# Two-layer hybrid backbone with SwiGLU FFNs, bidirectional SSD and pooling mixers

A Trainium2 kernel in Tile, and a series of changes to it. Each change is traced through the code, then its result is given.

The kernel keeps the residual stream transposed in eight SBUF tiles `XH`, context columns first and latent columns after, and runs layer 0 (FFN, SSD, FFN) and layer 1 (FFN, pooling, FFN) on it. Weights arrive by `nc.sync` DMA, and all but those of `ada` and `adan` are split by `wsplit` into high and low `F32R` parts; for the split ones TensorE accumulates three products per term in PSUM, while ScalarE, VectorE and GpSimd do activations, modulation and decays. The SSD section works on four head groups through generators whose steps are interleaved by the strings `PLAN0` and `PLAN`. All semaphores and slot releases come from the access history of the pool tiles. Pools are stacked in SBUF, each tile rounded up to a multiple of 32 bytes per partition, and the Trainium skill's page "SBUF — State Buffer" leaves at most 208 KiB per partition for them: 224 KiB less 16 KiB of DMA scratch.

## The inputs

The reference program's inputs, by name, type and shape:

~~~text
x: float32 [1, 256, 1024]
c: float32 [1, 1024]
ctx: float32 [1, 256, 1024]
c_ctx: float32 [1024]
ada_w: float32 [2, 1024, 9216]
ada_b: float32 [2, 9216]
norm_g: float32 [2, 3, 1024]
ffn_w_gate: float32 [2, 2, 1024, 2816]
ffn_w_up: float32 [2, 2, 1024, 2816]
ffn_w_down: float32 [2, 2, 2816, 1024]
ssd_w_in: float32 [1, 1024, 5184]
ssd_conv_w: float32 [1, 5, 3072]
ssd_conv_b: float32 [1, 3072]
ssd_a_log: float32 [1, 2, 32]
ssd_dt_bias: float32 [1, 2, 32]
ssd_d: float32 [1, 32]
ssd_norm_g: float32 [1, 2048]
ssd_w_out: float32 [1, 2048, 1024]
pool_w: float32 [1, 4, 256, 256]
pool_b: float32 [1, 4, 256]
pool_scale: float32 [1, 1024]
hy_w_in: float32 [0, 1024, 3072]
hy_conv_w: float32 [0, 3, 3072]
hy_conv_b: float32 [0, 3072]
hy_filt_w1: float32 [0, 33, 64]
hy_filt_b1: float32 [0, 64]
hy_filt_w2: float32 [0, 64, 64]
hy_filt_b2: float32 [0, 64]
hy_filt_w3: float32 [0, 64, 4096]
hy_filt_freq: float32 [0, 2, 64]
hy_bias: float32 [0, 2, 1024]
hy_w_out: float32 [0, 1024, 1024]
final_g: float32 [1024]
~~~

## The kernel

This version passes the check below.

~~~python
from collections import deque
from contextlib import ExitStack
import concourse.bass as bass
import concourse.tile as tile
from concourse import mybir
from concourse._compat import with_exitstack
F32 = mybir.dt.float32
F32R = mybir.dt.float32r
BF16 = mybir.dt.bfloat16
AF = mybir.ActivationFunctionType
ALU = mybir.AluOpType
P = 128
D = 1024
KD = D // P
F = 2816
NF = F // P
S = 256
NG = 4
HG = 8
HD = 64
EPS = 1e-6
C_NG = 0
C_FG = C_NG + 48
C_AB = C_FG + 8
C_CW = C_AB + 144
C_CB = C_CW + 120
C_PB = C_CB + 24
C_PS = C_PB + 8
C_DTB = C_PS + 8
C_ALOG = C_DTB + 1
C_DSK = C_ALOG + 64
C_CT = C_DSK + 32
C_END = C_CT + 16
LAT = slice(S, 2 * S)
PSUM_BANKS = {"a": 4, "b": 2, "c": 2}
PLAN0 = "AAAEAEEAEEEAEEEADAA"
PLAN = "BABAOBAOBEAEEOBEEEAOBEEEDABBABBAO"
@with_exitstack
def tile_hybrid_backbone(
    ctx: ExitStack,
    tc: tile.TileContext,
    hxT: bass.AP,
    cvec: bass.AP,
    pack: bass.AP,
    cst: bass.AP,
    pmat: bass.AP,
    gnorm: bass.AP,
    ada: bass.AP,
    adan: bass.AP,
    wgu: bass.AP,
    wd: bass.AP,
    win: bass.AP,
    wz: bass.AP,
    wout: bass.AP,
    poolw: bass.AP,
    outT: bass.AP,
):
    nc = tc.nc
    v, sc, pe, gp = nc.vector, nc.scalar, nc.tensor, nc.gpsimd
    const = ctx.enter_context(tc.tile_pool(name="const", bufs=1))
    xres = ctx.enter_context(tc.tile_pool(name="xres", bufs=1))
    wp = ctx.enter_context(tc.tile_pool(name="wp", bufs=4))
    tp = ctx.enter_context(tc.tile_pool(name="tp", bufs=2))
    small = ctx.enter_context(tc.tile_pool(name="small", bufs=4))
    stu = ctx.enter_context(ExitStack())
    upool = [stu.enter_context(tc.tile_pool(name="u0", bufs=1))]
    ps = ctx.enter_context(tc.tile_pool(name="ps", bufs=8, space=bass.MemoryType.PSUM))
    dram = ctx.enter_context(tc.tile_pool(name="dram", bufs=1, space=bass.MemoryType.DRAM))
    def bank(nm, tag):
        return ps.tile([P, 512], F32, tag=f"ps{tag}", name=nm, bufs=PSUM_BANKS[tag])
    def tmp(nm, tag, n=512):
        return tp.tile([P, 512], F32, tag=f"t{tag}", name=nm)[:, 0:n]
    def f32(ap):
        return ap.bitcast(F32)
    pk = const.tile([P, C_END], F32, name="pk")
    nc.sync.dma_start(pk, pack)
    cb2 = [const.tile([P, D], F32, name=f"cb{i}") for i in range(2)]
    XH = [xres.tile([P, 2 * S], F32, name=f"x{d}") for d in range(KD)]
    for d in range(KD):
        nc.sync.dma_start(XH[d], hxT[d * P : (d + 1) * P, :])
    cs = const.tile([P, 4 * P], F32, name="cs")
    nc.sync.dma_start(cs, cst)
    for i in range(2):
        nc.sync.dma_start(cb2[i], cvec[i : i + 1, :].to_broadcast([P, D]))
    X = [t[:, LAT] for t in XH]
    ident, tri = cs[:, 0:P], [cs[:, P : 2 * P], cs[:, 2 * P : 3 * P]]
    ones = cs[:, 3 * P : 4 * P]
    epsc = const.tile([P, 1], F32, name="epsc")
    v.memset(epsc, EPS)
    mhalf = const.tile([P, 4], F32, name="mhalf")
    v.memset(mhalf, -0.5)
    def col(c0, i=0):
        return pk[:, c0 + i : c0 + i + 1]
    M = [const.tile([P, 72, 2], F32, name=f"m{l}") for l in range(2)]
    def ada_tile(l, part, d, who):
        t = part * KD + d
        w = adap[-1].tile([P, D], F32, tag="adaw", name="adaw")
        nc.sync.dma_start(w, ada[l, t])
        for i in who:
            junk = tp.tile([P, D], BF16, tag="td", name="junk")
            v.scalar_tensor_tensor(
                junk, w, 1.0, cb2[i], op0=ALU.mult, op1=ALU.mult, accum_out=M[l][:, t, i : i + 1]
            )
    jobs, adap, pace = deque(), [], [0.0, 0.0]
    def ada_later(l, parts, who):
        for part in parts:
            for d in range(KD):
                jobs.append((l, part, d, who))
    def ada_some():
        pace[1] += pace[0]
        while pace[1] >= 1 and jobs:
            pace[1] -= 1
            ada_tile(*jobs.popleft())
    def ada_need(l, part):
        while any(j[:2] == (l, part) for j in jobs):
            ada_tile(*jobs.popleft())
    def mcol(l, i, part, nm):
        ada_need(l, part)
        o = const.tile([P, KD], F32, name=nm)
        a = part * KD
        b0 = C_AB + 72 * l + a
        v.tensor_tensor(o, M[l][:, a : a + KD, i], pk[:, b0 : b0 + KD], op=ALU.add)
        return o
    def scale_cols(l, i, sub, nm):
        s = mcol(l, i, 3 * sub + 1, nm + "s")
        o = const.tile([P, KD], F32, name=nm + "a")
        g0 = C_NG + (3 * l + sub) * KD
        v.scalar_tensor_tensor(o, s, 1.0, pk[:, g0 : g0 + KD], op0=ALU.add, op1=ALU.mult)
        return o
    def gate_cols(l, i, sub, factor, nm):
        m = mcol(l, i, 3 * sub + 2, nm + "m")
        if factor == 1.0:
            return m
        o = const.tile([P, KD], F32, name=nm + "g")
        v.tensor_scalar(o, m, factor, None, op0=ALU.mult)
        return o
    rings = [wp] * 4
    def wsplit(src, n=D):
        pool = rings.pop(0)
        rings.append(pool)
        r = pool.tile([P, D], F32, tag="raw", name="raw")
        nc.sync.dma_start(r[:, 0:n], src)
        hi = pool.tile([P, D], F32R, tag="hi", name="hi")
        sc.activation(hi[:, 0:n], r[:, 0:n], AF.Copy)
        lo = pool.tile([P, D], F32R, tag="lo", name="lo")
        v.tensor_tensor(lo[:, 0:n], r[:, 0:n], f32(hi[:, 0:n]), op=ALU.subtract)
        return hi, lo
    def mm3(out, wh, wl, xh, xl, start, stop):
        pe.matmul(out, wh, xh, start=start, stop=False)
        pe.matmul(out, wl, xh, start=False, stop=False)
        pe.matmul(out, wh, xl, start=False, stop=stop)
    def prod(o, w, k, u, tok):
        c = slice(k * P, (k + 1) * P)
        mm3(o, w[0][:, c], w[1][:, c], u[0][k][:, tok], u[1][k][:, tok], k == 0, k == KD - 1)
    class Norm:
        def __init__(self, T):
            self.T, self.acc, self.n = T, None, 0
        def add(self, x):
            if self.n == 0:
                self.acc = tp.tile([P, 512], F32, tag="nacc", name="nacc", bufs=1)[:, 0 : self.T]
                sc.activation(self.acc, x, AF.Square)
            else:
                q = tmp("nsq", "c", self.T)
                sc.activation(q, x, AF.Square)
                v.tensor_tensor(self.acc, self.acc, q, op=ALU.add)
            self.n += 1
        def finish(self):
            n = self.T // P
            p1 = bank("nst", "c")
            for j in range(n):
                pe.matmul(p1[:, j : j + 1], self.acc[:, j * P : (j + 1) * P], ones[:, 0:1], start=True, stop=True)
            ms = small.tile([P, 4], F32, tag="ms", name="ms")[:, 0:n]
            sc.activation(ms, p1[:, 0:n], AF.Identity, scale=1.0 / D, bias=epsc)
            r = small.tile([P, 4], F32, tag="rs", name="rs")[:, 0:n]
            gp.tensor_tensor(r, ms, mhalf[:, 0:n], op=ALU.pow)
            p2 = bank("nbc", "c")
            for j in range(n):
                pe.matmul(
                    p2[:, j * P : (j + 1) * P], r[:, j : j + 1].to_broadcast([P, P]), ident, start=True, stop=True
                )
            return p2[:, 0 : self.T]
    def modulate(d, x, rstd, ab, u):
        n = x.shape[-1]
        t = tmp("mt", "a", n)
        v.tensor_tensor(t, x, rstd, op=ALU.mult)
        w = tmp("mu", "b", n)
        for tok, a, b in ab:
            sc.activation(u[0][d][:, tok], t[:, tok], AF.Identity, scale=a, bias=b)
            gp.tensor_scalar(w[:, tok], t[:, tok], a, b, op0=ALU.mult, op1=ALU.add)
        v.tensor_tensor(u[1][d], w, f32(u[0][d]), op=ALU.subtract)
    def utiles(T):
        uh = [upool[0].tile([P, T], F32R, name=f"uh{d}", tag=f"uh{d}") for d in range(KD)]
        ul = [upool[0].tile([P, T], F32R, name=f"ul{d}", tag=f"ul{d}") for d in range(KD)]
        return uh, ul
    ALL = slice(0, 2 * S)
    ONE = slice(0, S)
    def swiglu(l, s, T, u, blocks, hid, nh, done, early):
        tok = slice(0, T)
        starts = [sum(blocks[:i]) for i in range(len(blocks))]
        hh, hl = {}, {}
        def gateup(f):
            if f in early:
                pt = early.pop(f)
            else:
                pt = []
                for w in range(2):
                    ws = wsplit(wgu[l, s, w, f])
                    o = bank("gu", "a")[:, tok]
                    for k in range(KD):
                        prod(o, ws, k, u, tok)
                    pt.append(o)
                    ada_some()
            sg = tmp("sg", "a", T)
            sc.activation(sg, pt[0], AF.Silu)
            h = tmp("hf", "b", T)
            v.tensor_tensor(h, sg, pt[1], op=ALU.mult)
            a = hid.tile([P, T], F32R, tag="hh", name="hh", bufs=nh)
            sc.activation(a, h, AF.Copy)
            b = hid.tile([P, T], F32R, tag="hl", name="hl", bufs=nh)
            v.tensor_tensor(b, h, f32(a), op=ALU.subtract)
            hh[f], hl[f] = a, b
        for bi, n in enumerate(blocks):
            f0 = starts[bi]
            for f in range(f0, f0 + n):
                if f not in hh:
                    gateup(f)
            if f0 + n < NF:
                gateup(f0 + n)
            for d in range(KD):
                o = bank("dn", "b")[:, tok]
                for i0 in range(0, n, 8):
                    m = min(8, n - i0)
                    wh, wl = wsplit(wd[l, s, d][:, (f0 + i0) * P : (f0 + i0 + m) * P], m * P)
                    for i in range(m):
                        c = slice(i * P, (i + 1) * P)
                        f = f0 + i0 + i
                        mm3(o, wh[:, c], wl[:, c], hh[f], hl[f], i0 + i == 0, i0 + i == n - 1)
                    ada_some()
                done(d, o, f0 + n == NF)
    def axpy(x, p, g):
        v.scalar_tensor_tensor(x, p, g, x, op0=ALU.mult, op1=ALU.add)
    def c1(t, d):
        return t[:, d : d + 1]
    u = utiles(2 * S)
    with ExitStack() as st:
        hid = st.enter_context(tc.tile_pool(name="fh0", bufs=1))
        adap.append(st.enter_context(tc.tile_pool(name="ada0", bufs=3)))
        wp0 = st.enter_context(tc.tile_pool(name="wp0", bufs=2))
        rings.extend([wp0] * 2)
        nrm = Norm(2 * S)
        for d in range(KD):
            nrm.add(XH[d])
        for i in range(2):
            sc.activation(cb2[i], cb2[i], AF.Silu)
        cT = const.tile([P, KD, 2], F32, name="cT")
        sc.activation(cT, pk[:, C_CT : C_CT + 16].rearrange("p (k i) -> p k i", i=2), AF.Silu)
        rstd = nrm.finish()
        sb1 = const.tile([P, KD], F32, name="sb1")
        v.tensor_scalar(sb1, pk[:, C_AB + KD : C_AB + 2 * KD], 1.0, None, op0=ALU.add)
        a00 = const.tile([P, KD, 2], F32, name="a00")
        b00 = const.tile([P, KD, 2], F32, name="b00")
        pm = bank("pm", "c")
        ws, outs = [], []
        for d in range(KD):
            w = wp.tile([P, D], F32, tag="raw", name="adan")
            nc.sync.dma_start(w, adan[d])
            for k in range(KD):
                pe.matmul(pm[:, 2 * d : 2 * d + 2], w[:, k * P : (k + 1) * P], cT[:, k, :], start=k == 0, stop=k == KD - 1)
            ada_tile(0, 0, d, (0, 1))
            v.tensor_scalar(
                a00[:, d, :], pm[:, 2 * d : 2 * d + 2], sb1[:, d : d + 1], pk[:, C_NG + d : C_NG + d + 1],
                op0=ALU.add, op1=ALU.mult,
            )
            v.tensor_scalar(b00[:, d, :], M[0][:, d, :], col(C_AB, d), None, op0=ALU.add)
            if d < 6:
                ws.append(wsplit(wgu[0, 0, d % 2, d // 2]))
                outs.append(bank("gu", "a" if d < 4 else "b"))
            modulate(
                d, XH[d], rstd,
                [(ONE, a00[:, d, 1:2], b00[:, d, 1:2]), (LAT, a00[:, d, 0:1], b00[:, d, 0:1])], u,
            )
            if d < 6:
                for k in range(d + 1):
                    prod(outs[d], ws[d], k, u, ALL)
            for b in range(min(d, 6)):
                prod(outs[b], ws[b], d, u, ALL)
        early = {f: outs[2 * f : 2 * f + 2] for f in range(3)}
        ada_later(0, (2, 3, 4), (0, 1))
        ada_later(0, (5, 6, 7, 8), (0,))
        ada_later(1, (0, 1, 2), (0,))
        pace[0] = 80 / 60
        nrm = Norm(2 * S)
        gates = []
        def done(d, o, last):
            if not gates:
                gates.extend([gate_cols(0, 1, 0, 0.5, "g00c"), gate_cols(0, 0, 0, 0.5, "g00x")])
            axpy(XH[d][:, ONE], o[:, ONE], c1(gates[0], d))
            axpy(X[d], o[:, LAT], c1(gates[1], d))
            if last:
                nrm.add(XH[d])
        swiglu(0, 0, 2 * S, u, (8, 8, 6), hid, 9, done, early)
        assert not jobs
    rings[:] = [wp] * 4
    with ExitStack() as st:
        scp = st.enter_context(tc.tile_pool(name="scp", bufs=1))
        sd = st.enter_context(tc.tile_pool(name="sd", bufs=2))
        rstd = nrm.finish()
        u = utiles(2 * S)
        a = [scale_cols(0, i, 1, f"a01{i}") for i in range(2)]
        b = [mcol(0, i, 3, f"b01{i}") for i in range(2)]
        m5 = gate_cols(0, 0, 1, 1.0, "g01x")
        hw = scp.tile([P, 144], F32, name="hw")
        v.tensor_scalar(hw, pk[:, C_CW : C_CW + 144], 0.5, None, op0=ALU.mult)
        for d in range(KD):
            modulate(d, XH[d], rstd, [(ONE, c1(a[1], d), c1(b[1], d)), (LAT, c1(a[0], d), c1(b[0], d))], u)
        def inproj(t, lat_only=False):
            ws = wsplit(win[t])
            tok = LAT if lat_only else ALL
            o = bank("ip", "a")[:, tok]
            for k in range(KD):
                prod(o, ws, k, u, tok)
            return o
        def inproj_many(ts):
            ws = [wsplit(win[t]) for t in ts]
            os_ = [bank("ip", "a") for t in ts]
            for k in range(KD):
                for w, o in zip(ws, os_):
                    prod(o, w, k, u, ALL)
            return os_
        def conv(o, t, out):
            n = o.shape[-1]
            ov = o.rearrange("p (s t) -> p s t", t=S)
            a = tp.tile([P, 512], F32, tag="ca", name="ca", bufs=2)[:, 0:n]
            avw = a.rearrange("p (s t) -> p s t", t=S)
            sc.activation(a, o, AF.Identity, scale=hw[:, 5 * t + 2 : 5 * t + 3], bias=hw[:, 120 + t : 121 + t])
            for k in (0, 1, 3, 4):
                off = k - 2
                lo, hi = max(0, -off), S - max(0, off)
                v.scalar_tensor_tensor(
                    avw[:, :, lo:hi], ov[:, :, lo + off : hi + off], hw[:, 5 * t + k : 5 * t + k + 1],
                    avw[:, :, lo:hi], op0=ALU.mult, op1=ALU.add,
                )
            th = tmp("cth", "d", n)
            sc.activation(th, a, AF.Tanh)
            v.scalar_tensor_tensor(out, th, 1.0, a, op0=ALU.add, op1=ALU.mult)
        def tokens_first(src, dst):
            pt = bank("ptr", "b")
            for j in range(4):
                pe.transpose(pt[:, j * P : (j + 1) * P], src[:, j * P : (j + 1) * P], ident)
            sc.activation(dst, pt.rearrange("p (j c) -> p j c", c=P), AF.Copy)
        def bc8(ap):
            return ap.unsqueeze(2).to_broadcast([P, HG, HD])
        def h8(ap):
            return ap.rearrange("p (h x) -> p h x", x=HD)
        def stage_a(g, ready, A):
            order = [16 + g, 4 * g, 20 + g, 4 * g + 1, 4 * g + 2, 4 * g + 3]
            A["Bt"] = sd.tile([P, 4, P], F32, tag="Bt", name="Bt")
            A["xt"] = sd.tile([P, 4, 512], F32, tag="xt", name="xt")
            wait = []
            def flush():
                for src, dst in wait:
                    tokens_first(src, dst)
                wait.clear()
            for t in order:
                lat_only = t == 20 + g
                o = ready.pop(t) if t in ready else inproj(t, lat_only)
                flush()
                if lat_only:
                    A["CT"] = XH[6 + g % 2][:, ONE]
                    conv(o, t, A["CT"])
                elif t == 16 + g:
                    A["BT"] = sd.tile([P, 512], F32, tag="BT", name="BT")
                    conv(o, t, A["BT"])
                    wait.append((A["BT"], A["Bt"]))
                else:
                    q = t - 4 * g
                    xs = sd.tile([P, 512], F32, tag="xs", name="xs")
                    conv(o, t, xs)
                    wait.append((xs, A["xt"][:, :, q * P : (q + 1) * P]))
                yield
            flush()
            yield
        def decays(g, EM):
            for d in range(2):
                h0 = 32 * d + HG * g
                em = sd.tile([P, HG, 2, P], F32, tag="em", name="em")
                src = acd[h0 : h0 + HG, :].rearrange("h t -> (h t)").unsqueeze(0).to_broadcast([P, HG * S])
                nc.sync.dma_start(em.rearrange("p h j t -> p (h j t)"), src)
                EM.append(em)
            yield
            for d in range(2):
                for h in range(HG):
                    e = EM[d][:, h]
                    hc = 32 * d + HG * g + h
                    for j in range(2):
                        gp.tensor_scalar(
                            e[:, j, :], e[:, j, :], ac[:, 2 + j, hc : hc + 1], 0.0, op0=ALU.subtract, op1=ALU.min
                        )
                    if h % 2:
                        e = EM[d][:, h - 1 : h + 1]
                        sc.activation(e, e, AF.Exp)
                        yield
        def decays_cb(g, A, EM):
            BT, CT = A["BT"], A["CT"]
            pcb = bank("pcb", "b")
            for j in range(2):
                pe.matmul(
                    pcb[:, j * P : (j + 1) * P], BT[:, S + j * P : S + (j + 1) * P], CT[:, j * P : (j + 1) * P],
                    start=True, stop=True,
                )
            for d in range(2):
                cbm = XH[2 * (g % 2) + d][:, ONE].rearrange("p (j t) -> p j t", t=P)
                v.tensor_tensor(
                    cbm, pcb[:, 0:S].rearrange("p (j t) -> p j t", t=P),
                    tri[d].unsqueeze(1).to_broadcast([P, 2, P]), op=ALU.mult,
                )
                for j in range(2):
                    e = EM[d][:, :, j, :]
                    v.tensor_tensor(e, e, cbm[:, j, :].unsqueeze(1).to_broadcast([P, HG, P]), op=ALU.mult)
        def stage_b(g, A, EM):
            CT, Bt, xt = A["CT"], A["Bt"], A["xt"]
            hin = []
            for d in range(2):
                hs = slice(32 * d + HG * g, 32 * d + HG * g + HG)
                ph = bank("ph", "c")
                for j in range(2):
                    x2 = tmp("x2", "a")
                    v.tensor_tensor(h8(x2), h8(xt[:, j, :]), bc8(w2[:, j, hs]), op=ALU.mult)
                    pe.matmul(ph, Bt[:, j, :], x2, start=j == 0, stop=j == 1)
                h0 = sd.tile([P, 512], F32, tag="h0", name="h0")
                sc.activation(h0, ph, AF.Copy)
                j = 2 + d
                x2 = tmp("x2", "a")
                v.tensor_tensor(h8(x2), h8(xt[:, j, :]), bc8(w2[:, j, hs]), op=ALU.mult)
                p1 = bank("p1", "c")
                pe.matmul(p1, Bt[:, j, :], x2, start=True, stop=True)
                h1 = sd.tile([P, 512], F32, tag="h1", name="h1")
                gp.tensor_tensor(h8(h1), h8(h0), bc8(eL[:, hs]), op=ALU.mult)
                v.tensor_tensor(h1, h1, p1, op=ALU.add)
                hin.append((h0, h1))
                yield
            ys = []
            for j in range(2):
                xl = xt[:, 2 + j, :]
                xd = []
                for d in range(2):
                    hs = slice(32 * d + HG * g, 32 * d + HG * g + HG)
                    t = sd.tile([P, 512], F32, tag="xd", name="xd", bufs=2)
                    gp.tensor_tensor(h8(t), h8(xl), bc8(dtk[:, 2 + j, hs]), op=ALU.mult)
                    xd.append(t)
                y = sd.tile([P, 512], F32, tag="y", name="y")
                gp.tensor_tensor(h8(y), h8(xl), bc8(pk[:, C_DSK + HG * g : C_DSK + HG * g + HG]), op=ALU.mult)
                py = bank("py", "c")
                for h in range(HG):
                    hc = slice(h * HD, (h + 1) * HD)
                    for d in range(2):
                        pe.matmul(py[:, hc], EM[d][:, h, j, :], xd[d][:, hc], start=d == 0, stop=d == 1)
                v.tensor_tensor(y, y, py, op=ALU.add)
                for d in range(2):
                    po = bank("po", "c")
                    pe.matmul(po, CT[:, j * P : (j + 1) * P], hin[d][0 if j == d else 1], start=True, stop=True)
                    hs = slice(32 * d + HG * g, 32 * d + HG * g + HG)
                    t = tmp("yo", "b")
                    v.tensor_tensor(h8(t), h8(po), bc8(ea[:, j, hs]), op=ALU.mult)
                    v.tensor_tensor(y, y, t, op=ALU.add)
                ys.append(y)
                yield
            gn = [XH[4 + i][:, ONE] for i in range(2)]
            for i in range(2):
                c0 = g * 512 + i * S
                nc.sync.dma_start(gn[i], gnorm[:, c0 : c0 + S].to_broadcast([P, S]))
            pz = [bank("pz", "a") for j in range(2)]
            for kp in range(4):
                wh, wl = wsplit(wz[g, kp])
                for k in (2 * kp, 2 * kp + 1):
                    c = slice((k % 2) * 512, (k % 2) * 512 + 512)
                    for j in range(2):
                        tcol = slice(S + j * P, S + (j + 1) * P)
                        pe.matmul(pz[j], u[0][k][:, tcol], wh[:, c], start=k == 0, stop=False)
                        pe.matmul(pz[j], u[0][k][:, tcol], wl[:, c], start=False, stop=False)
                        pe.matmul(pz[j], u[1][k][:, tcol], wh[:, c], start=False, stop=k == KD - 1)
                if kp == 1:
                    yield
            for j in range(2):
                y = ys[j]
                th = tmp("zth", "c")
                sc.activation(th, pz[j], AF.Tanh, scale=0.5)
                v.scalar_tensor_tensor(th, th, 1.0, pz[j], op0=ALU.add, op1=ALU.mult)
                v.tensor_tensor(y, y, th, op=ALU.mult)
                ss = small.tile([P, 1], F32, tag="ss", name="ss")
                sc.activation(th, y, AF.Square, accum_out=ss)
                ms = small.tile([P, 1], F32, tag="ms1", name="ms1")
                sc.activation(ms, ss, AF.Identity, scale=0.25 / 512, bias=epsc)
                r = small.tile([P, 1], F32, tag="rs1", name="rs1")
                gp.tensor_tensor(r, ms, mhalf[:, 0:1], op=ALU.pow)
                r2 = small.tile([P, 1], F32, tag="rs2", name="rs2")
                v.tensor_scalar(r2, r, 0.5, None, op0=ALU.mult)
                for i in range(2):
                    c = slice(i * S, (i + 1) * S)
                    v.scalar_tensor_tensor(y[:, c], y[:, c], r2, gn[i], op0=ALU.mult, op1=ALU.mult)
            yield
            yh = sd.tile([P, 4, S], F32R, tag="yh", name="yh", bufs=1)
            yl = sd.tile([P, 4, S], F32R, tag="yl", name="yl", bufs=1)
            for j in range(2):
                pt = bank("pyt", "b")
                for i in range(4):
                    pe.transpose(pt[:, i * P : (i + 1) * P], ys[j][:, i * P : (i + 1) * P], ident)
                pv = pt.rearrange("p (i t) -> p i t", t=P)
                c = slice(j * P, (j + 1) * P)
                sc.activation(yh[:, :, c], pv, AF.Copy)
                v.tensor_tensor(yl[:, :, c], pv, f32(yh[:, :, c]), op=ALU.subtract)
                yield
            A["y"] = yh, yl
        def stage_o(g, A):
            yh, yl = A["y"]
            for d2 in range(KD // 2):
                wh, wl = wsplit(wout[g, d2])
                for q in range(2):
                    d = 2 * d2 + q
                    o = bank("op", "a")[:, 0:S]
                    for i in range(4):
                        c = slice((4 * q + i) * P, (4 * q + i + 1) * P)
                        mm3(o, wh[:, c], wl[:, c], yh[:, i, :], yl[:, i, :], i == 0, i == 3)
                    axpy(X[d], o, c1(m5, d))
                    if g == NG - 1:
                        nrm.add(X[d])
                yield
        first = [24, 16, 0]
        ready = dict(zip(first, inproj_many(first)))
        o = ready.pop(24)
        raw = tmp("dtr", "c")
        sc.activation(raw, o, AF.Identity, bias=col(C_DTB))
        ptr = bank("dtt", "b")
        for j in range(4):
            pe.transpose(ptr[:, j * P : (j + 1) * P], raw[:, j * P : (j + 1) * P], ident)
        ptk = ptr.rearrange("p (j c) -> p j c", c=P)[:, :, 64:128]
        def t64(nm, tag):
            return tmp(nm, tag, 256).rearrange("p (j c) -> p j c", c=64)
        dtk = scp.tile([P, 4, 64], F32, name="dtk")
        e, w, nr, ln = t64("dte", "a"), t64("dtw", "a"), t64("dtn", "b"), t64("dtl", "b")
        sc.activation(e, ptk, AF.Abs)
        sc.activation(e, e, AF.Exp, scale=-1.0)
        v.tensor_scalar(w, e, 1.0, None, op0=ALU.add)
        v.scalar_tensor_tensor(nr, w, -1.0, e, op0=ALU.add, op1=ALU.subtract)
        sc.activation(ln, w, AF.Ln)
        sc.activation(w, ln, AF.Exp, scale=-1.0)
        v.tensor_tensor(nr, nr, w, op=ALU.mult)
        v.tensor_tensor(ln, ln, nr, op=ALU.subtract)
        v.scalar_tensor_tensor(dtk, ptk, 0.0, ln, op0=ALU.max, op1=ALU.add)
        Ab = scp.tile([P, 64], F32, name="Ab")
        sc.activation(Ab, pk[:, C_ALOG : C_ALOG + 64], AF.Exp)
        dtA = scp.tile([P, 4, 64], F32, name="dtA")
        v.scalar_tensor_tensor(
            dtA, dtk, -1.0, Ab.unsqueeze(1).to_broadcast([P, 4, 64]), op0=ALU.mult, op1=ALU.mult
        )
        pr = bank("par", "b")
        for j in range(2):
            for d in range(2):
                pe.matmul(
                    pr[32 * d : 32 * d + 32, j * P : (j + 1) * P],
                    dtA[:, 2 + j, 32 * d : 32 * d + 32], tri[d], start=True, stop=True,
                )
        acr = tmp("acr", "d", S)[0:64, :]
        sc.activation(acr, pr[0:64, 0:S], AF.Copy)
        acd = dram.tile([64, S], F32, name="acd")
        nc.sync.dma_start(acd, acr)
        pac, pto = bank("pac", "c"), bank("pto", "c")
        for j in range(4):
            for d in range(2):
                c = slice(j * 64 + 32 * d, j * 64 + 32 * d + 32)
                pe.matmul(pac[:, c], tri[d], dtA[:, j, 32 * d : 32 * d + 32], start=True, stop=True)
        pe.matmul(pto[:, 0:256], ones, dtA.rearrange("p j c -> p (j c)"), start=True, stop=True)
        ac = scp.tile([P, 4, 64], F32, name="ac")
        to = t64("to", "c")
        v.tensor_copy(ac, pac[:, 0:256].rearrange("p (j c) -> p j c", c=64))
        v.tensor_copy(to, pto[:, 0:256].rearrange("p (j c) -> p j c", c=64))
        ea = scp.tile([P, 2, 64], F32, name="ea")
        sc.activation(ea, ac[:, 2:4, :], AF.Exp)
        w2 = scp.tile([P, 4, 64], F32, name="w2")
        v.tensor_tensor(w2, to, ac, op=ALU.subtract)
        for j, d, k in ((0, 0, 1), (1, 1, 0)):
            c = slice(32 * d, 32 * d + 32)
            v.tensor_tensor(w2[:, j, c], w2[:, j, c], to[:, k, c], op=ALU.add)
        sc.activation(w2, w2, AF.Exp)
        v.tensor_tensor(w2, w2, dtk, op=ALU.mult)
        eL = scp.tile([P, 64], F32, name="eL")
        for d in range(2):
            c = slice(32 * d, 32 * d + 32)
            sc.activation(eL[:, c], to[:, 2 + d, c], AF.Exp)
        nrm = Norm(S)
        A, EM, prev = {}, [], None
        gens = {"A": stage_a(0, ready, A), "E": decays(0, EM)}
        def run(plan, g):
            for what in plan:
                if what == "D":
                    if gens["E"] is not None:
                        decays_cb(g, *gens["cb"])
                elif gens.get(what) is not None:
                    next(gens[what], None)
            for what, gen in gens.items():
                assert what == "cb" or gen is None or next(gen, "end") == "end", what
        gens["cb"] = A, EM
        run(PLAN0, 0)
        for g in range(NG):
            more = g + 1 < NG
            An, EMn = {}, []
            gens = {
                "A": stage_a(g + 1, {}, An) if more else None,
                "B": stage_b(g, A, EM),
                "E": decays(g + 1, EMn) if more else None,
                "O": stage_o(g - 1, prev) if g else None,
                "cb": (An, EMn),
            }
            run(PLAN, g + 1)
            prev, A, EM = A, An, EMn
        for _ in stage_o(NG - 1, prev):
            pass
    stu.close()
    st3 = ctx.enter_context(ExitStack())
    upool[0] = st3.enter_context(tc.tile_pool(name="u1", bufs=1))
    work = st3.enter_context(tc.tile_pool(name="fw1", bufs=1))
    hid = st3.enter_context(tc.tile_pool(name="fh1", bufs=1))
    wp1 = st3.enter_context(tc.tile_pool(name="wp1", bufs=2))
    rings.extend([wp1] * 2)
    adap.append(st3.enter_context(tc.tile_pool(name="ada1", bufs=3)))
    def sub_u(l, sub, nrm):
        rstd = nrm.finish()
        u = utiles(S)
        a, b = scale_cols(l, 0, sub, f"a{l}{sub}"), mcol(l, 0, 3 * sub, f"b{l}{sub}")
        for d in range(KD):
            modulate(d, X[d], rstd, [(ONE, c1(a, d), c1(b, d))], u)
        return u
    def ffn(l, s, sub, nrm):
        u = sub_u(l, sub, nrm)
        ws = [wsplit(wgu[l, s, i % 2, i // 2]) for i in range(4)]
        outs = [bank("gu", "a")[:, ONE] for i in range(4)]
        for k in range(KD):
            for w, o in zip(ws, outs):
                prod(o, w, k, u, ONE)
        early = {f: outs[2 * f : 2 * f + 2] for f in range(2)}
        gates = []
        nxt = Norm(S)
        def done(d, o, last):
            if not gates:
                gates.append(gate_cols(l, 0, sub, 0.5, f"gf{l}{sub}"))
            axpy(X[d], o, c1(gates[0], d))
            nxt.add(X[d])
        swiglu(l, s, S, u, (NF,), hid, NF, done, early)
        assert not jobs
        return nxt
    pace[0] = 24 / 60
    ada_later(1, (3, 4, 5), (0,))
    nrm = ffn(0, 1, 2, nrm)
    ada_later(1, (6, 7, 8), (0,))
    nrm = ffn(1, 0, 0, nrm)
    u = sub_u(1, 1, nrm)
    g5 = gate_cols(1, 0, 1, 1.0, "g11")
    gs = const.tile([P, KD], F32, name="gs")
    v.tensor_tensor(gs, g5, pk[:, C_PS : C_PS + KD], op=ALU.mult)
    nrm = Norm(S)
    for gg in range(2):
        pw = wsplit(poolw[gg])
        pmh, pml = wsplit(pmat[gg])
        for q in range(2):
            g = 2 * gg + q
            qh, ql = [], []
            for j in range(2):
                o = bank("pq", "a")[:, 0:S]
                tcol = slice(j * P, (j + 1) * P)
                for ct in range(2):
                    c = slice((2 * q + ct) * S, (2 * q + ct + 1) * S)
                    k = 2 * g + ct
                    mm3(o, u[0][k][:, tcol], u[1][k][:, tcol], pw[0][:, c], pw[1][:, c], ct == 0, ct == 1)
                a = work.tile([P, S], F32R, tag="qh", name="qh", bufs=3)
                sc.activation(a, o, AF.Copy)
                b = work.tile([P, S], F32R, tag="ql", name="ql", bufs=3)
                v.tensor_tensor(b, o, f32(a), op=ALU.subtract)
                qh.append(a)
                ql.append(b)
            for dd in range(2):
                d = 2 * g + dd
                o = bank("pp", "b")[:, 0:S]
                for j in range(2):
                    c = slice((2 * q + j) * S, (2 * q + j + 1) * S)
                    dc = slice(dd * P, (dd + 1) * P)
                    mm3(o, qh[j][:, dc], ql[j][:, dc], pmh[:, c], pml[:, c], j == 0, j == 1)
                t = tmp("pt", "a", S)
                v.tensor_scalar(t, o, col(C_PB, d), gs[:, d : d + 1], op0=ALU.add, op1=ALU.mult)
                v.tensor_tensor(X[d], X[d], t, op=ALU.add)
                nrm.add(X[d])
    nrm = ffn(1, 1, 2, nrm)
    rstd = nrm.finish()
    for d in range(KD):
        o = tmp("ot", "a", S)
        v.scalar_tensor_tensor(o, X[d], col(C_FG, d), rstd, op0=ALU.mult, op1=ALU.mult)
        nc.sync.dma_start(outT[d * P : (d + 1) * P, :], o)
def _layout(inputs):
    import numpy as np
    a = {k: np.asarray(x) for k, x in inputs.items()}
    f = np.float32
    def cols(x):
        return x.reshape(-1, P).T
    def tiles(w, nk):
        n = w.shape[1] // P
        return w.reshape(nk, P, n, P).transpose(2, 1, 0, 3).reshape(n, P, nk * P)
    pack = np.concatenate(
        [
            cols(a["norm_g"]), cols(a["final_g"]), cols(a["ada_b"]),
            a["ssd_conv_w"][0].reshape(5, 24, P).transpose(2, 1, 0).reshape(P, 120),
            cols(a["ssd_conv_b"]), cols(a["pool_b"]), cols(a["pool_scale"]),
            np.concatenate([np.zeros(64, f), a["ssd_dt_bias"].reshape(64)])[:, None],
            np.broadcast_to(a["ssd_a_log"].reshape(1, 64), (P, 64)),
            np.broadcast_to(a["ssd_d"].reshape(1, 32), (P, 32)),
            np.stack([a["c"].reshape(D), a["c_ctx"].reshape(D)]).reshape(2, KD, P).transpose(2, 1, 0).reshape(P, 16),
        ],
        axis=1,
    )
    assert pack.shape[1] == C_END
    i = np.arange(P)
    cst = np.concatenate(
        [np.eye(P), i[:, None] <= i[None, :], i[:, None] >= i[None, :], np.ones((P, P))], axis=1
    ).astype(f)
    pm = np.zeros((NG, S, S))
    rows, width = S // 64, 64
    for g, w in enumerate((2, 4, 8, 16)):
        def box(n):
            p = np.arange(n)
            hi, lo = np.minimum(p + w - w // 2, n), np.maximum(p - w // 2, 0)
            return ((p[None, :] >= lo[:, None]) & (p[None, :] < hi[:, None])) / (hi - lo)[:, None]
        pm[g] = np.kron(box(rows), box(width)) - np.eye(S)
    pmat = pm.transpose(0, 2, 1).reshape(2, 2, 2, P, S).transpose(0, 3, 1, 2, 4).reshape(2, P, 4 * S).astype(f)
    w_in = a["ssd_w_in"][0]
    wgu = np.stack(
        [
            np.stack([np.stack([tiles(a[n][l, s], KD) for n in ("ffn_w_gate", "ffn_w_up")]) for s in range(2)])
            for l in range(2)
        ]
    )
    wd = np.stack([np.stack([tiles(a["ffn_w_down"][l, s], NF) for s in range(2)]) for l in range(2)])
    win = np.concatenate([tiles(w_in[:, 2048:5120], KD), tiles(w_in[:, 5056:5184], KD)])
    wz = w_in[:, :2048].reshape(4, 2, P, 4, 512).transpose(3, 0, 2, 1, 4).reshape(4, 4, P, 1024)
    wout = a["ssd_w_out"][0].reshape(4, 4, P, 4, 2, P).transpose(0, 3, 2, 4, 1, 5).reshape(4, 4, P, 1024)
    pw = a["pool_w"][0].reshape(2, 2, 2, P, 256).transpose(0, 3, 1, 2, 4).reshape(2, P, 1024)
    ada = np.stack([a["ada_w"][l].T.reshape(72, P, D) for l in range(2)])
    return {
        "hxT": np.concatenate([a["ctx"][0].T, a["x"][0].T], axis=1),
        "cvec": np.concatenate([a["c"].reshape(1, D), a["c_ctx"].reshape(1, D)]),
        "pack": pack, "cst": cst, "pmat": pmat, "gnorm": a["ssd_norm_g"].reshape(1, 2048),
        "ada": ada, "adan": tiles(a["ada_w"][0][:, D : 2 * D], KD), "wgu": wgu, "wd": wd, "win": win, "wz": wz,
        "wout": wout, "poolw": pw,
    }
def kernel(**inputs):
    import numpy as _np
    import concourse.bacc as _bacc
    import concourse.tile as _tile
    from concourse import mybir as _mybir
    from concourse.bass_utils import run_bass_kernel_spmd as _run
    nc = _bacc.Bacc("TRN2", target_bir_lowering=False, num_devices=1)
    arrays, args = {}, []
    for name, a in _layout(inputs).items():
        a = _np.ascontiguousarray(a)
        arrays[f"in_{name}_dram"] = a
        args.append(nc.dram_tensor(f"in_{name}_dram", a.shape, _mybir.dt.from_np(a.dtype), kind="ExternalInput").ap())
    args.append(nc.dram_tensor("out_0_dram", (D, S), _mybir.dt.float32, kind="ExternalOutput").ap())
    with _tile.TileContext(nc) as tc:
        tile_hybrid_backbone(tc, *args)
    r = _run(nc, [arrays], core_ids=[0])
    return _np.ascontiguousarray(r.results[0]["out_0_dram"].T)[None]
~~~

## The check

Each version is built for the chip and then run in the instruction-level simulator with its race detector on. The run must end, and the outputs must be finite and agree with the reference within bounds. A version can fail by a data race (a PSUM bank conflict among them), a semaphore race, a deadlock, NaN or inf, wrong values, a read of memory that it has not written, or a refusal by the build. The simulator fills memory that was never written with NaN and refuses most reads of bytes that still belong to an earlier tile. Tile gives a tile its slot at its first write; tiles of one tag take their slots in the order in which the code first writes them, while other ready work may be reordered; a deadlock over slots is found when the kernel is built.

## Change 1, to the kernel above

~~~diff
--- before.py
+++ after.py
@@ -393,12 +393,15 @@
                     e = EM[d][:, h]
                     hc = 32 * d + HG * g + h
                     for j in range(2):
-                        gp.tensor_scalar(
-                            e[:, j, :], e[:, j, :], ac[:, 2 + j, hc : hc + 1], 0.0, op0=ALU.subtract, op1=ALU.min
-                        )
+                        if h % 2 == 0:
+                            v.tensor_scalar(
+                                e[:, j, :], e[:, j, :], ac[:, 2 + j, hc : hc + 1], 0.0, op0=ALU.subtract, op1=ALU.min
+                            )
+                        else:
+                            sc.activation(e[:, j, :], e[:, j, :], AF.Relu, scale=-1.0, bias=ac[:, 2 + j, hc : hc + 1])
                     if h % 2:
-                        e = EM[d][:, h - 1 : h + 1]
-                        sc.activation(e, e, AF.Exp)
+                        sc.activation(EM[d][:, h - 1], EM[d][:, h - 1], AF.Exp)
+                        sc.activation(EM[d][:, h], EM[d][:, h], AF.Exp, scale=-1.0)
                         yield
         def decays_cb(g, A, EM):
             BT, CT = A["BT"], A["CT"]
~~~

Each head's subtract-and-clamp on `em` moves off GpSimd: even heads use `v.tensor_scalar`, odd heads a ScalarE Relu of `ac` minus `em`, and the paired Exp splits in two, the odd one with `scale=-1.0`. Two things are to be checked: whether the odd heads' Relu and negated Exp equal exp of the clamped difference, and whether each Exp is ordered after both `j` halves of its head are written.

For an odd head, the line with `AF.Relu, scale=-1.0, bias=ac[:, 2 + j, hc : hc + 1]` computes max(ac − e, 0), which is −min(e − ac, 0). The later Exp with `scale=-1.0` turns this into exp(min(e − ac, 0)). Even heads apply `ALU.subtract` and then `ALU.min` with 0.0 on VectorE, and their Exp takes that value directly. Both forms agree, and every exponent is at most 0, so masked entries stay finite. The Trainium skill's page "ScalarE: Activation LUTs" states that relu is a filler present in every table set.

When `h` is odd, the code has already written `j = 0` and `j = 1` of head `h - 1` on VectorE and of head `h` on ScalarE. `EM[d][:, h - 1]` and `EM[d][:, h]` each span both halves, 256 columns. Each Exp therefore overlaps two recorded writes and receives a dependency on both, including the ScalarE pair. The generator still yields 1 + 2 × 4 = 9 times, which matches the nine `E` letters of `PLAN0` and of `PLAN`. Both places hold.

Verdict: it passes the check.

Result: the version passed the check.

## Change 2, to the kernel above

This one passes the check and is taken as given; a later change starts from it.

~~~diff
--- before.py
+++ after.py
@@ -416,7 +416,9 @@
                 )
                 for j in range(2):
                     e = EM[d][:, :, j, :]
-                    v.tensor_tensor(e, e, cbm[:, j, :].unsqueeze(1).to_broadcast([P, HG, P]), op=ALU.mult)
+                    v.scalar_tensor_tensor(
+                        e, e, 1.0, cbm[:, j, :].unsqueeze(1).to_broadcast([P, HG, P]), op0=ALU.min, op1=ALU.mult
+                    )
         def stage_b(g, A, EM):
             CT, Bt, xt = A["CT"], A["Bt"], A["xt"]
             hin = []
@@ -574,6 +576,8 @@
         to = t64("to", "c")
         v.tensor_copy(ac, pac[:, 0:256].rearrange("p (j c) -> p j c", c=64))
         v.tensor_copy(to, pto[:, 0:256].rearrange("p (j c) -> p j c", c=64))
+        nac = scp.tile([P, 2, 64], F32, name="nac")
+        v.tensor_scalar(nac, ac[:, 2:4, :], -1.0, None, op0=ALU.mult)
         ea = scp.tile([P, 2, 64], F32, name="ea")
         sc.activation(ea, ac[:, 2:4, :], AF.Exp)
         w2 = scp.tile([P, 4, 64], F32, name="w2")
~~~

## Change 3, to the kernel above

~~~diff
--- before.py
+++ after.py
@@ -393,12 +393,8 @@
                     e = EM[d][:, h]
                     hc = 32 * d + HG * g + h
                     for j in range(2):
-                        gp.tensor_scalar(
-                            e[:, j, :], e[:, j, :], ac[:, 2 + j, hc : hc + 1], 0.0, op0=ALU.subtract, op1=ALU.min
-                        )
+                        sc.activation(e[:, j, :], e[:, j, :], AF.Exp, bias=nac[:, j, hc : hc + 1])
                     if h % 2:
-                        e = EM[d][:, h - 1 : h + 1]
-                        sc.activation(e, e, AF.Exp)
                         yield
         def decays_cb(g, A, EM):
             BT, CT = A["BT"], A["CT"]
@@ -574,6 +570,8 @@
         to = t64("to", "c")
         v.tensor_copy(ac, pac[:, 0:256].rearrange("p (j c) -> p j c", c=64))
         v.tensor_copy(to, pto[:, 0:256].rearrange("p (j c) -> p j c", c=64))
+        nac = scp.tile([P, 2, 64], F32, name="nac")
+        v.tensor_scalar(nac, ac[:, 2:4, :], -1.0, None, op0=ALU.mult)
         ea = scp.tile([P, 2, 64], F32, name="ea")
         sc.activation(ea, ac[:, 2:4, :], AF.Exp)
         w2 = scp.tile([P, 4, 64], F32, name="w2")
~~~

The GpSimd subtract-and-clamp and the paired Exp in `decays` are replaced by one ScalarE Exp per head and half, biased by a new tile `nac` that holds negated `ac`. Two things are to be checked: whether the unclamped Exp stays finite wherever `tri` in `decays_cb` is to zero it, and whether `nac[:, j, hc]` is the negative of `ac[:, 2 + j, hc]` and fits in `scp`.

For `d = 0`, `ac` is a prefix sum of `dtA` within a 128-token chunk, and `dtA` is −dt · exp(a_log), which is negative. At partition s and column t, `em` plus `nac` equals acd[t] − ac[s]. Where `tri[0]` is 1, s ≤ t, this is at most 0. Where `tri[0]` is 0 it is positive, and at s = 127, t = 0 it is the sum of 127 products dt · A. `dtk` is a softplus and `Ab` an exponential, so no line bounds that sum.

An fp32 exponential overflows above 88.7, an average product of 0.7 per token. Softplus of zero is 0.693, so with dt inputs near zero a head with `Ab` above about 1 reaches that in the masked corner. With `ALU.min` against 0.0 gone, the ScalarE Exp itself writes inf into `e[:, j, :]` of `em`, ahead of `decays_cb`. The mask would not recover it, since inf × 0 is NaN.

`nac` is `ac[:, 2:4, :]` times −1.0, so index `j` matches `2 + j`. Its 0.5 KiB brings the SBUF stack to 207.0625 KiB of 208. Sign and space are right; the range is not.

Verdict: it produces NaN or inf.

Result: the version produced NaN or inf.

~~~text
NonfiniteError: dt.float32@em_3420_set+1280:[[2048, 128], [1, 128]]_acted has 719 nonfinite elements, 4.388427734375%
~~~

## Change 4, to the kernel above

~~~diff
--- before.py
+++ after.py
@@ -571,9 +571,11 @@
                 pe.matmul(pac[:, c], tri[d], dtA[:, j, 32 * d : 32 * d + 32], start=True, stop=True)
         pe.matmul(pto[:, 0:256], ones, dtA.rearrange("p j c -> p (j c)"), start=True, stop=True)
         ac = scp.tile([P, 4, 64], F32, name="ac")
-        to = t64("to", "c")
+        to = scp.tile([P, 4, 64], F32, name="to")
         v.tensor_copy(ac, pac[:, 0:256].rearrange("p (j c) -> p j c", c=64))
         v.tensor_copy(to, pto[:, 0:256].rearrange("p (j c) -> p j c", c=64))
+        nac = scp.tile([P, 2, 64], F32, name="nac")
+        v.tensor_scalar(nac, ac[:, 2:4, :], -1.0, None, op0=ALU.mult)
         ea = scp.tile([P, 2, 64], F32, name="ea")
         sc.activation(ea, ac[:, 2:4, :], AF.Exp)
         w2 = scp.tile([P, 4, 64], F32, name="w2")
@@ -615,9 +617,7 @@
             prev, A, EM = A, An, EMn
         for _ in stage_o(NG - 1, prev):
             pass
-    stu.close()
     st3 = ctx.enter_context(ExitStack())
-    upool[0] = st3.enter_context(tc.tile_pool(name="u1", bufs=1))
     work = st3.enter_context(tc.tile_pool(name="fw1", bufs=1))
     hid = st3.enter_context(tc.tile_pool(name="fh1", bufs=1))
     wp1 = st3.enter_context(tc.tile_pool(name="wp1", bufs=2))
~~~

The tile `to` moves into `scp`, an unread tile `nac` is added there, and `u0` stays open to serve the later `utiles(S)` calls in place of `u1`. Two things are to be checked: whether `u0` at its `2 * S` slot size fits in SBUF beside `fw1`, `fh1`, `wp1` and `ada1`, and whether the larger `scp` fits beside `sd` and the pools open with it.

`u0` has sixteen slots of 512 × 4 bytes, 32 KiB, fixed by the `utiles(2 * S)` calls. With `const` 14.25, `xres` 16, `wp` 48, `tp` 22 and `small` 0.75 it makes 133 KiB. In the last section `fw1` adds 6, `fh1` 44, `wp1` 24 and `ada1` 12, so the stack would be 219 KiB against 208 KiB usable. Keeping `u0` open is one fault, due at `ada1`.

`scp` holds `hw` 576 bytes, `dtk`, `dtA`, `ac` and `w2` 1024 each, `ea` 512, and `Ab` and `eL` 256 each, 5.5625 KiB in all. `to` adds 1 KiB and `nac` 0.5 KiB, which gives 7.0625 KiB. Tag `tc` of `tp` keeps its size for its other tiles, so the move saves nothing. `sd` needs 68 KiB, and 133 + 7.0625 + 68 is 208.0625 KiB, which exceeds 208.

`sd` is opened in the SSD `with` block, before `st3` exists and so before `ada1`. Its overflow is met first, and the build stops at `sd`.

Verdict: the build refuses it.

Result: the version was refused by the build.

~~~text
ValueError: Not enough space for pool "sd" with 68 kb per partition, max_allocated=0 in MemoryType.SB. There was 67.78125 kb per partition left
  Pool allocated at kernel.py:306
  line 766, in kernel: tile_hybrid_backbone(tc, *args)
~~~

## Change 5, on top of change 2

~~~diff
--- before.py
+++ after.py
@@ -62,8 +62,7 @@
     wp = ctx.enter_context(tc.tile_pool(name="wp", bufs=4))
     tp = ctx.enter_context(tc.tile_pool(name="tp", bufs=2))
     small = ctx.enter_context(tc.tile_pool(name="small", bufs=4))
-    stu = ctx.enter_context(ExitStack())
-    upool = [stu.enter_context(tc.tile_pool(name="u0", bufs=1))]
+    u0 = ctx.enter_context(tc.tile_pool(name="u0", bufs=1))
     ps = ctx.enter_context(tc.tile_pool(name="ps", bufs=8, space=bass.MemoryType.PSUM))
     dram = ctx.enter_context(tc.tile_pool(name="dram", bufs=1, space=bass.MemoryType.DRAM))
     def bank(nm, tag):
@@ -189,8 +188,8 @@
             gp.tensor_scalar(w[:, tok], t[:, tok], a, b, op0=ALU.mult, op1=ALU.add)
         v.tensor_tensor(u[1][d], w, f32(u[0][d]), op=ALU.subtract)
     def utiles(T):
-        uh = [upool[0].tile([P, T], F32R, name=f"uh{d}", tag=f"uh{d}") for d in range(KD)]
-        ul = [upool[0].tile([P, T], F32R, name=f"ul{d}", tag=f"ul{d}") for d in range(KD)]
+        uh = [u0.tile([P, T], F32R, name=f"uh{d}", tag=f"uh{d}") for d in range(KD)]
+        ul = [u0.tile([P, T], F32R, name=f"ul{d}", tag=f"ul{d}") for d in range(KD)]
         return uh, ul
     ALL = slice(0, 2 * S)
     ONE = slice(0, S)
@@ -562,7 +561,7 @@
                     pr[32 * d : 32 * d + 32, j * P : (j + 1) * P],
                     dtA[:, 2 + j, 32 * d : 32 * d + 32], tri[d], start=True, stop=True,
                 )
-        acr = tmp("acr", "d", S)[0:64, :]
+        acr = scp.tile([64, S], F32, name="acr")
         sc.activation(acr, pr[0:64, 0:S], AF.Copy)
         acd = dram.tile([64, S], F32, name="acd")
         nc.sync.dma_start(acd, acr)
@@ -573,7 +572,7 @@
                 pe.matmul(pac[:, c], tri[d], dtA[:, j, 32 * d : 32 * d + 32], start=True, stop=True)
         pe.matmul(pto[:, 0:256], ones, dtA.rearrange("p j c -> p (j c)"), start=True, stop=True)
         ac = scp.tile([P, 4, 64], F32, name="ac")
-        to = t64("to", "c")
+        to = scp.tile([P, 4, 64], F32, name="to")
         v.tensor_copy(ac, pac[:, 0:256].rearrange("p (j c) -> p j c", c=64))
         v.tensor_copy(to, pto[:, 0:256].rearrange("p (j c) -> p j c", c=64))
         nac = scp.tile([P, 2, 64], F32, name="nac")
@@ -619,9 +618,7 @@
             prev, A, EM = A, An, EMn
         for _ in stage_o(NG - 1, prev):
             pass
-    stu.close()
     st3 = ctx.enter_context(ExitStack())
-    upool[0] = st3.enter_context(tc.tile_pool(name="u1", bufs=1))
     work = st3.enter_context(tc.tile_pool(name="fw1", bufs=1))
     hid = st3.enter_context(tc.tile_pool(name="fh1", bufs=1))
     wp1 = st3.enter_context(tc.tile_pool(name="wp1", bufs=2))
~~~

The pool `u0` is held for the whole kernel and replaces `u1`, while `acr` and `to` leave their rotating `tmp` tags for tiles of their own in `scp`. Two things are to be checked: whether `scp` with `acr`, `to` and `nac` fits in SBUF beside `sd` and `u0`, and whether `u0` at its `2 * S` slot size fits beside `fw1`, `fh1`, `wp1` and `ada1`.

The version it starts from has 5.5625 KiB of `scp` tiles besides `nac` at 0.5 KiB. `to` is `[P, 4, 64]`, 1 KiB per partition. `acr` is `[64, S]`, also 1 KiB, and its bytes are reserved on all 128 partitions although only 64 rows are used. `scp` becomes 8.0625 KiB. Leaving tags `td` and `tc` frees nothing in `tp`, since `junk`, `cth`, `nsq` and `zth` keep those slots.

The outer pools are `const` 14.25, `xres` 16, `wp` 48, `tp` 22, `small` 0.75 and `u0` 32, together 133 KiB. `sd` needs 68 KiB. The sum 133 + 8.0625 + 68 is 209.0625 KiB, above the 208 KiB usable, so `sd` does not fit.

For the last section, `u0` keeps 2 KiB slots and 32 KiB, and `fw1` 6, `fh1` 44, `wp1` 24 and `ada1` 12 raise 133 to 219 KiB. That is a second fault, at `ada1`. `sd` is opened in the SSD block, ahead of every `st3` pool, so its overflow is reached first and ends the build.

Verdict: the build refuses it.

Result: the version was refused by the build.

~~~text
ValueError: Not enough space for pool "sd" with 68 kb per partition, max_allocated=0 in MemoryType.SB. There was 66.78125 kb per partition left
  Pool allocated at kernel.py:305
  line 767, in kernel: tile_hybrid_backbone(tc, *args)
~~~
